# A change to a kernel

A Trainium2 kernel in raw Bass. Each change is traced through the code before it is run; then its result is given, and at the end why.

## The inputs

From the reference program:

~~~python
D_MODEL = 2048
BATCH = 1
SEQ = 256
DEPTH = 2
MIX_WIDTH = 2048
CONV_WIDTH = 1024
CONV_KERNEL = 31
MOBA_HEADS = 8
MOBA_HEAD_DIM = 128
MOBA_WIDTH = MOBA_HEADS * MOBA_HEAD_DIM
MOBA_BLOCK = 256
MOBA_TOPK = 3
MOBA_QCHUNK = 32
EVEN_IN = 3 * CONV_WIDTH + 4 * MOBA_WIDTH
DSA_HEADS = 16
DSA_HEAD_DIM = 128
DSA_WIDTH = DSA_HEADS * DSA_HEAD_DIM
Q_LORA = 512
KV_LORA = 256
IDX_HEADS = 16
IDX_DIM = 64
DSA_TOPK_MAX = 256
DSA_QCHUNK = 128
ODD_IN = Q_LORA + KV_LORA + IDX_DIM + IDX_HEADS + DSA_WIDTH
N_EVEN = (DEPTH + 1) // 2
N_ODD = DEPTH // 2
EPS = 1e-6
DEPTH_2 = 1
CHUNK = 64
GDN_HEAD_DIM = 128
GDN_WIDTH = D_MODEL // 2
GDN_HEADS = GDN_WIDTH // GDN_HEAD_DIM
SC_WIDTH = D_MODEL - GDN_WIDTH
GDN_CONV = 4
SC_CONV = 3
FFN_CONV = 3
N_MEM = 256
XATTN_HEADS = 4
XATTN_HEAD_DIM = D_MODEL // XATTN_HEADS
D_FF = ((8 * D_MODEL // 3 + 255) // 256) * 256
N_MIX_IN = 4 * GDN_WIDTH + 2 * GDN_HEADS + 3 * SC_WIDTH
_drawn_inputs = setup_inputs
def setup_inputs(seed=0):
    out = dict(first_inputs(seed))
    for name, value in second_inputs(seed + 1).items():
        if name != "x":
            out[name + "_2"] = value
    return out
def setup_inputs(seed=0):
    import zlib
    import numpy as np
    out = dict(_drawn_inputs(seed))
    spreads = {}
    factors = {'even_norm': 7.387,
     'even_b_glu': 8.0,
     'even_b_dw': 5.939,
     'even_conv_ln_g': 8.0,
     'even_conv_ln_b': 8.0,
     'even_b_pw': 6.928,
     'odd_norm': 4.069,
     'odd_q_norm': 5.566,
     'odd_kv_norm': 8.0,
     'odd_ik_ln_g': 5.506,
     'odd_ik_ln_b': 6.53,
     'mix_norm_2': 3.703,
     'gdn_out_norm_2': 34.821,
     'xattn_norm_2': 8.0,
     'mem_norm_2': 8.0,
     'ffn_norm_2': 21.149,
     'final_norm_2': 7.853}
    for name, (base, spread) in spreads.items():
        noise = np.random.default_rng([zlib.crc32(name.encode()), seed]).standard_normal(out[name].shape)
        drawn = base * np.exp(spread * noise) if base else spread * noise
        out[name] = jnp.asarray(drawn.astype(out[name].dtype))
    for name, factor in factors.items():
        out[name] = (out[name] * factor).astype(out[name].dtype)
    return out
~~~

## The kernel

This version passes the check below. Parts that the changes do not touch are left out, as marked.

~~~python
from contextlib import ExitStack, contextmanager
import numpy as np
import concourse.bass as bass
from concourse import mybir
F32 = mybir.dt.float32
F32R = mybir.dt.float32r
ACT = mybir.ActivationFunctionType
ALU = mybir.AluOpType
AX_X = mybir.AxisListType.X
P = 128
T = 256
TT = T // P
D = 2048
KT = D // P
# ... lines 15 to 19 left out
HEADS = 8
MOBA_SCALE = DSA_SCALE = 128 ** -0.5
TAKEN = -3.0e38
DSA_HEADS = 16
# ... lines 24 to 28 left out
CHUNK = 64
N_MEM = 256
XH = 4
X_SCALE = (D // XH) ** -0.5
XT = D // XH // P
D_FF = 5632
FT = D_FF // P
A_ODD, A_X = HEADS, HEADS + DSA_HEADS
# ... lines 37 to 43 left out
class Seg:
    def __init__(self, name, units, kt, staged, tm=False):
        self.name, self.units, self.kt, self.staged, self.tm = name, units, kt, staged, tm
def segments():
    s = [Seg("e_gt", 8, 16, False), Seg("e_val", 8, 16, True), Seg("e_k", 8, 16, False),
         Seg("e_q", 8, 16, False), Seg("e_v", 8, 16, False, tm=True), Seg("e_bgate", 8, 16, True),
         Seg("e_agate", 8, 16, False), Seg("e_pw", 8, 8, True), Seg("e_out", 16, 16, True),
         Seg("o_small", 8, 16, False), Seg("o_gate", 16, 16, False), Seg("o_iq", 8, 4, False),
         Seg("o_q", 16, 4, False), Seg("o_out", 16, 16, True),
# ... lines 53 to 60 stand in the diff
    st = STG
    for g in s:
        g.n0, g.s0, g.c0 = n, st, c
# ... lines 64 to 68 left out
class Chain:
    def __init__(self, eng, sem):
        self.eng, self.sem, self.n, self.reg = eng, sem, 0, None
    def count(self):
        return self.n if self.reg is None else self.n + self.reg
    def link(self, ins):
        self.n += 1
        ins.then_inc(self.sem, 1)
        self.eng.wait_ge(self.sem, self.count())
    @contextmanager
    def loop(self, first, end, step):
        n0 = self.n
        with self.eng.Fori(first, end) as i:
            self.reg = (i - first) * step if step else None
            yield i
        assert self.n - n0 == step, f"the loop's body has {self.n - n0} links, not {step}"
        self.reg = None
        self.n = n0 + step * (end - first)
# ... lines 87 to 106 left out
        for name, src in table:
# ... lines 108 to 113 left out
class Steps:
    def __init__(self):
        self.count, self.place, self.order = {}, {}, []
        add = self.add
# ... lines 118 to 144 left out
    def add(self, eng, name, *key):
        self.count[eng] = self.count.get(eng, 0) + 1
        self.place[name, key] = (eng, self.count[eng])
# ... lines 148 to 150 left out
def build(nc, a, out, upto=99):
    S = segments()
    order = list(S.values())
    n_units = order[-1].n0 + order[-1].units
    loads, COL, TABLES = param_rows(a)
    base = (nc.sbuf_base + 31) // 32 * 32
    at = [0]
    def place(name, shape, dt=F32, off=None):
        size = int(np.prod(shape[1:])) * 4
        if off is None:
            off, at[0] = at[0], (at[0] + size + 31) // 32 * 32
        assert base + off + size <= nc.sbuf_usable_end, (name, base + off + size - nc.sbuf_usable_end)
        return nc.alloc_sbuf_tensor_at(name, shape, dt, offset=base + off)
    KB = 1024
# ... lines 165 to 168 left out
    H_OFF = at[0]
# ... lines 170 to 172 left out
    prm = place("prm", [P, TABLES * P])
    ident = place("ident", [P, P])
    ones = place("ones", [P, P])
    causal = place("causal", [P, TT, T])
    eps = place("eps", [P, 1])
    rstd = place("rstd", [P, T])
    xsq = place("xsq", [P, T])
    psq = place("psq", [P, T])
    SCR = at[0]
    at[0] += 8 * KB + 256
    AR = at[0]
    hf = place("hf", [P, 2, 4, T], off=SCR)
    rows = place("rows", [P, TABLES, P], off=AR)
    xin = place("xin", [P, TT, D], off=AR + 8 * KB)
# ... lines 187 to 195 left out
    pe_p = place("pe_p", [P, 2, TT, T], off=SCR)
    pe_pt = place("pe_pt", [P, 2, TT, T], off=SCR + 4 * KB)
# ... lines 198 to 204 left out
    ik = place("ik", [P, T], off=AR + 40 * KB)
    iw = psq
# ... lines 207 to 212 stand in the diff
    isum = place("isum", [P, TT, T], off=H_OFF + 24 * KB)
    iwork = place("iwork", [P, TT, T], off=H_OFF + 26 * KB)
# ... lines 215 to 245 left out
    state = place("state", [P, GH, P], off=H_OFF + 16 * KB)
    st_tmp = place("st_tmp", [P, GH, P], off=H_OFF + 20 * KB)
# ... lines 248 to 257 stand in the diff
    cvu = place("cvu", [P, 2, T], off=AR + 34 * KB)
    fsg = place("fsg", [P, 2, T], off=AR + 36 * KB)
# ... lines 260 to 263 left out
    ps = [nc.alloc_psum_tensor(f"ps{i}", [P, 512], F32) for i in range(8)]
    acc = ps[0:ACC]
    names = ["params_loaded", "x_loaded", "consts_ready", "rows_turned", "prm_ready",
             "in_turned", "in_ready", "hi_ready", "lo_ready", "acc_ready", "drained", "posted",
             "sumsq_ready", "stat_ready", "std_ready", "rstd_ready", "hf_ready", "hhi_ready", "h_ready",
             "conv_tap", "conv_mean", "conv_centred", "conv_sq", "conv_var", "conv_std", "conv_normed", "conv_silu",
             "scores_ready", "masked", "max_ready", "exp_done", "p_ready", "pt_turned", "pt_ready",
             "o_ready", "o_drained", "out_turned", "out_ready", "stored",
# ... lines 272 to 278 stand in the diff
    loaded = [nc.alloc_semaphore(f"ring_loaded{i}") for i in range(RING)]
    extra = {S["o_small"].c0 + 3: 2}
# ... lines 281 to 299 left out
    def chunk_src(g, c, k):
        cols2 = 2 * P
        w1, w2 = a["even_w_in"][0], a["w_mix_in_2"][0]
        start = {"e_gt": (w1, CW), "e_val": (w1, 0), "e_q": (w1, 3 * CW), "e_k": (w1, 4 * CW),
                 "e_v": (w1, 5 * CW), "e_bgate": (w1, 6 * CW), "e_agate": (w1, 2 * CW),
                 "e_pw": (a["even_w_pw"][0], 0), "e_out": (a["even_w_out"][0], 0),
                 "o_gate": (a["odd_w_in"][0], Q_LORA + KV_LORA + IDX_DIM + IDX_HEADS),
# ... lines 307 to 313 stand in the diff
            return [(slice(0, cols2), wview(w, g)[:, :, bass.ds(k * cols2 + col, cols2)])]
        if g.name == "o_small":
# ... lines 316 to 342 left out
    def _(sp):
# ... lines 344 to 369 left out
        sp.dma_start(out[0].rearrange("(t p) d -> p t d", p=P), xin[:]).then_inc(sem["stored"], 16)
        sp.wait_ge(sem["stored"], 16)
    @block.gpsimd
    def _(pool):
        ch = Chain(pool, sem["pool_chain"])
# ... lines 375 to 377 left out
        ch.link(pool.affine_select(out=ident[:], in_=ident[:], compare_op=ALU.not_equal, fill=1.0, base=0,
                                   pattern=[[-1, P]], channel_multiplier=1))
        ch.link(pool.memset(causal[:], 0.0))
        pool.affine_select(out=causal[:], in_=causal[:], compare_op=ALU.is_ge, fill=NEG, base=0,
# ... lines 382 to 387 stand in the diff
            ready(0)
            ch.link(pool.tensor_tensor(xsq[:], source[:, 0], source[:, 0], ALU.mult))
            with ch.loop(1, KT - 1, 2) as k:
                ready(k)
                square(source[:, bass.ds(k, 1), :].rearrange("p a t -> p (a t)"))
                ch.link(pool.tensor_tensor(xsq[:], xsq[:], psq[:], ALU.add))
# ... lines 394 to 404 stand in the diff
                if h == 0:
                    pool.wait_ge(sem["top_ready"], 1)
                    pool.wait_ge(sem["acc_ready"], S["o_q"].n0 + 16)
            else:
# ... lines 409 to 416 stand in the diff
                v = mat[m][:, cols]
# ... lines 418 to 421 left out
            first, second, both = slice(0, CHUNK), slice(CHUNK, P), slice(0, P)
# ... lines 423 to 434 left out
            pool.dma_start(sm["alog"][:], a["gdn_a_log_2"].to_broadcast([P, GH])).then_inc(sem["gdn_loaded"], 16)
            pool.dma_start(sm["dtb"][:], a["gdn_dt_bias_2"].to_broadcast([P, GH])).then_inc(sem["gdn_loaded"], 16)
            pool.memset(ones[0:1, 0:1], 1.0).then_inc(sem["masks_ready"], 1)
            after(pool, "ab_turn")
            pool.wait_ge(sem["acc_ready"], S["g_ab"].n0 + 1)
            for hh in range(2):
                pool.memset(gt[hh]["vn"][:], 0.0)
# ... lines 442 to 453 stand in the diff
                up = S[f"f_up{part}"]
                if part:
                    down = S[f"f_down{part - 1}"]
                    pool.wait_ge(sem["acc_ready"], down.n0 + down.units)
                with ch.loop(0, tiles // 2, 1) as i:
                    pool.wait_ge(sem["ffn_silu"], i + BODY0[part] + 1)
                    pool.wait_ge(sem["posted"], 4 * i + up.s0 + 4)
                    pool.tensor_tensor(fpr[:], fsg[:], cvu[:], ALU.mult).then_inc(sem["ffn_prod"], 1)
                    pool.wait_ge(sem["ffn_prod"], i + BODY0[part] + 1)
                    t = bass.ds(2 * i, 2)
                    ch.link(pool.tensor_copy(act_hi[:, t, :], fpr[:]))
                    pool.tensor_tensor(act_lo[:, t, :], fpr[:], act_hi[:, t, :].bitcast(F32), ALU.subtract)\
                        .then_inc(sem["act_ready"], 1)
                    pool.wait_ge(sem["act_ready"], i + BODY0[part] + 1)
            sumsq(x, lambda k: pool.wait_ge(sem["posted"], S["f_down2"].s0 + k + 1), 7)
# ... lines 469 to 471 left out
    def _(pe):
        mm = nc.tensor.matmul
        def unit(g, j, n, i=None, rhs=None, tiles_ready=None, act0=None):
# ... lines 475 to 478 left out
                pe.wait_ge(sem["drained"], k0 - ACC + 1)
            xh, xl = rhs or (h_hi, h_lo)
            o = bank(n)
            for tok in range(TT if g.tm else 1):
                for k in range(g.kt):
                    if tiles_ready is not None and k % 4 == 0:
                        pe.wait_ge(sem["h_ready"], tiles_ready + k // 4 + 1)
                    if act0 is not None and k % 2 == 0:
                        pe.wait_ge(sem["act_ready"], act0 + k // 2 + 1)
                    first, end = k == 0, k == g.kt - 1
# ... lines 489 to 494 left out
                    else:
                        mm(o[:m, 0:T], whi[slot][:, k, 0:m], xh[:, k, :], start=first, stop=False)
# ... lines 497 to 514 stand in the diff
            r = COL["rows", t]
            ins = nc.tensor.transpose(ps[2 + t // 4][:, (t % 4) * P:(t % 4) * P + r], rows[0:r, t, :], ident[0:r, 0:r])
        ins.then_inc(sem["rows_turned"], 1)
        pe.wait_ge(sem["x_loaded"], 16)
        def turn_in(group0):
            for g in range(8):
                if g >= 2:
                    pe.wait_ge(sem["in_ready"], group0 + g - 1)
                for k in (2 * g, 2 * g + 1):
                    for t in range(TT):
# ... lines 525 to 532 stand in the diff
        def attention(heads, a0, scores, values, last_unit, one_o=False):
            pe.wait_ge(sem["drained"], last_unit)
            def turn(h):
                a_ = a0 + h
                pe.wait_ge(sem["p_ready"], a_ + 1)
                if a_ >= 2:
                    pe.wait_ge(sem["pt_ready"], a_ - 1)
                for kt in range(TT):
                    for qt in range(TT):
                        ins = nc.tensor.transpose(ps[4 + a_ % 2][:, kt * T + qt * P:kt * T + qt * P + P],
                                                  p_tile(a_)[:, qt, kt * P:(kt + 1) * P], ident[:])
                ins.then_inc(sem["pt_turned"], 1)
            for s in range(heads + 2):
                if s < heads:
                    a_ = a0 + s
                    if a_ >= 2:
                        pe.wait_ge(sem["masked"], a_ - 1)
                    scores(s, ps[2 + a_ % 2]).then_inc(sem["scores_ready"], 1)
                if 1 <= s <= heads:
                    turn(s - 1)
                if s >= 2:
                    a_ = a0 + s - 2
                    pe.wait_ge(sem["pt_ready"], a_ + 1)
                    if a_ >= 2:
                        pe.wait_ge(sem["o_drained"], a_ if one_o else a_ - 1)
                    values(s - 2, a_).then_inc(sem["o_ready"], 1)
        def p_tile(a_):
            return pe_p[:, a_ % 2]
# ... lines 561 to 579 left out
        pe.wait_ge(sem["h_ready"], 6)
        seg("e_pw")
        seg("e_out", 6)
        if upto > 1:
# ... lines 584 to 603 left out
            pe.wait_ge(sem["drained"], S["o_iq"].n0 + 8)
# ... lines 605 to 614 left out
            pe.wait_ge(sem["drained"], S["o_q"].n0 + 16)
            for s in range(DSA_HEADS + 4):
# ... lines 617 to 629 left out
                    pe.wait_ge(sem["masked"], a_ - 1)
# ... lines 631 to 634 left out
                    ins.then_inc(sem["scores_ready"], 1)
                if 2 <= s <= DSA_HEADS + 1:
                    a_ = A_ODD + s - 2
                    pe.wait_ge(sem["p_ready"], a_ + 1)
                    pe.wait_ge(sem["pt_ready"], a_)
# ... lines 640 to 643 left out
                    ins.then_inc(sem["pt_turned"], 1)
# ... lines 645 to 647 left out
                    pe.wait_ge(sem["pt_ready"], a_ + 1)
# ... lines 649 to 656 left out
                if s >= 4:
                    h = s - 4
                    pe.wait_ge(sem["ol_drained"], h + 1)
                    pe.wait_ge(sem["o_drained"], A_ODD + h)
                    for ct in range(CKT):
                        ins = mm(ps[7][:, 0:T], uv[:, h % UKS, ct, :], olat[:, h % 2, ct, :],
                                 start=(ct == 0), stop=(ct == CKT - 1))
                    ins.then_inc(sem["o_ready"], 1)
# ... lines 665 to 671 stand in the diff
            tr = nc.tensor.transpose
            A, B, C = (lambda hh: ps[2 + hh]), (lambda hh: ps[4 + hh]), (lambda hh: ps[6 + hh])
# ... lines 674 to 681 left out
            def tile(hh, name):
                return lambda i: gt[hh][name][:, i, :]
            def ab_turn():
                pe.wait_ge(sem["drained"], S["g_ab"].n0 + 1)
                pe.wait_ge(sem["posted"], S["g_b"].s0 + 8)
# ... lines 687 to 791 left out
                        kv_turn=kv_turn, w_t=w_t, t_t=t_t, uw=uw, w_state=w_state, o_state=o_state, o_sum=o_sum)
            for name, key in steps.of("pe"):
# ... lines 794 to 829 stand in the diff
            for part in range(3):
# ... lines 831 to 844 left out
            pe.wait_ge(sem["y_ready"], KT)
        pe.wait_ge(sem["posted"], last[-1].s0 + last[-1].units)
        turn_out(lambda g: None)
    @block.scalar
    def _(act):
        af = nc.scalar.activation
        for t, r, name, src in loads:
# ... lines 852 to 862 left out
                act.wait_ge(sem["acc_ready"], kn - WHL + 1)
            u0 = ((n - g.n0) % 2) * P
            af(whi[slot][:, 0:g.kt, 0:m], ring[c % RING][:, 0:g.kt, u0:u0 + m], ACT.Copy).then_inc(sem["hi_ready"], 1)
        def drain(g, n, i=None):
            j, kn = n - g.n0, n if i is None else n + 4 * i
            act.wait_ge(sem["acc_ready"], kn + 1)
            jj = j if i is None else j + 4 * i
            src = bank(n)[:, 0:T]
# ... lines 871 to 873 left out
                act.wait_ge(sem["posted"], ks - STG + 1)
# ... lines 875 to 893 left out
            elif g.name == "o_gate":
                ins = af(gate[:, at_j, :].rearrange("p a t -> p (a t)"), src, ACT.Silu)
            elif g.name == "g_z":
# ... lines 897 to 906 stand in the diff
                ins = af(ab[0:2 * GH, :], src[0:2 * GH], ACT.Copy)
            elif g.name in ("o_iq", "o_q"):
# ... lines 909 to 911 left out
            ins.then_inc(sem["drained"], 1)
        def col(name, j=0):
            return prm[:, bass.ds(j + COL[name], 1)]
# ... lines 915 to 924 left out
            act.wait_ge(sem["posted"], S["g_qkv"].s0 + 4 * i + 4)
            v = qkv[:, bass.ds(4 * i, 4), :].rearrange("p a t -> p (a t)")
            af(v, v, ACT.Silu).then_inc(sem["qkv_silu"], 1)
        def seg(name, late=None):
            g = S[name]
            straight = g.units % 4 != 0 or g.name == "o_small"
            for j in range(g.units if straight else 4):
                split_to(g.n0 + j + 1)
                drain_to(g.n0 + j + 1 - LAG)
                if late:
                    late(0, j)
            if not straight and g.units > 4:
                with act.Fori(1, g.units // 4) as i:
                    for b in range(4):
                        split(g, None, g.n0 + b, i)
                        drain(g, g.n0 + b - LAG, i)
                        if late:
                            late(i, b)
                st["split"], st["drained"] = g.n0 + g.units, g.n0 + g.units - LAG
        def section(name):
            drain_to(S[name].n0)
# ... lines 946 to 953 stand in the diff
        def h_round(group0, groups, source, ready):
# ... lines 955 to 960 stand in the diff
        for name in ("e_gt", "e_val", "e_k", "e_q", "e_v"):
            seg(name)
        section("e_bgate")
        def exp_step(a_, p):
            act.wait_ge(sem["max_ready"], a_ + 1)
            for qt in range(TT):
                ins = af(p[:, a_ % 2, qt, :], p[:, a_ % 2, qt, :], ACT.Exp, bias=small[:, a_ % 2, qt:qt + 1],
                         accum_out=small[:, a_ % 2, 2 + qt:3 + qt])
            ins.then_inc(sem["exp_done"], 1)
        def pt_step(a_, pt, src, used, h):
            act.wait_ge(sem["pt_turned"], a_ + 1)
            if h >= 2:
                act.wait_ge(used, h - 1)
            af(pt[:, a_ % 2].rearrange("p a t -> p (a t)"), src[:], ACT.Copy).then_inc(sem["pt_ready"], 1)
        def softmax(heads, a0, p, pt):
            for s in range(heads + 1):
                if s < heads:
                    exp_step(a0 + s, p)
                if s >= 1:
                    a_ = a0 + s - 1
                    pt_step(a_, pt, ps[4 + a_ % 2], sem["o_ready"], a_)
# ... lines 982 to 988 left out
        act.wait_ge(sem["h_ready"], 4)
# ... lines 990 to 996 left out
        act.wait_ge(sem["acc_ready"], S["e_pw"].n0 + 8)
        act.wait_ge(sem["posted"], S["e_pw"].s0 + 8)
# ... lines 999 to 1002 left out
        else:
# ... lines 1004 to 1009 left out
            act.wait_ge(sem["drained"], S["o_small"].n0 + 8)
# ... lines 1011 to 1015 left out
            act.wait_ge(sem["h_ready"], 14)
# ... lines 1017 to 1019 left out
            act.wait_ge(sem["acc_ready"], S["o_gate"].n0 + 16)
# ... lines 1021 to 1030 left out
            for s in range(DSA_HEADS + 3):
# ... lines 1032 to 1034 left out
                        act.wait_ge(sem["scores_ready"], A_ODD + s - 1)
# ... lines 1036 to 1038 left out
                if 2 <= s <= DSA_HEADS + 1:
                    pt_step(A_ODD + s - 2, pe_pt, ps[4], sem["ol_ready"], s - 2)
                if s >= 3:
                    h = s - 3
                    act.wait_ge(sem["ol_ready"], h + 1)
                    if h >= 2:
                        act.wait_ge(sem["o_ready"], A_ODD + h - 1)
                    af(olat[:, h % 2].rearrange("p a t -> p (a t)"), ps[5][:], ACT.Copy).then_inc(sem["ol_drained"], 1)
            act.wait_ge(sem["o_drained"], A_ODD + DSA_HEADS)
            h_round(15, 4, lambda q: gate[:, 4 * q:4 * q + 4], lambda q: None)
            seg("o_out")
            drain_to(S["o_out"].n0 + 16)
# ... lines 1051 to 1057 stand in the diff
                if b == 3 and not (isinstance(i, int) and i == 0):
                    late_silu(i - 1)
# ... lines 1060 to 1122 left out
            def o_root(s):
# ... lines 1124 to 1126 left out
                return af(grt[:, s % 2].rearrange("p a t -> p (a t)"), ps[2 + s % 2][:], ACT.Sqrt, bias=eps[:],
                          scale=1.0 / P)
# ... lines 1129 to 1138 left out
            h_round(23, 4, lambda q: (qkv if q < 2 else ysc)[:, 4 * (q % 2):4 * (q % 2) + 4], lambda q: None)
            seg("g_out")
# ... lines 1141 to 1159 stand in the diff
            drain_to(S["x_out"].n0 + 16)
        if upto > 4:
# ... lines 1162 to 1164 left out
            for part in range(3):
                bodies = FFN_PARTS[part][1] // 2
                def gate_silu(i):
                    act.wait_ge(sem["posted"], 4 * i + S[f"f_up{part}"].s0 + 2)
                    free = i + BODY0[part]
                    if not isinstance(free, int) or free > 0:
                        act.wait_ge(sem["ffn_prod"], free)
                    af(fsg[:].rearrange("p a t -> p (a t)"), cvg[:].rearrange("p a t -> p (a t)"), ACT.Silu)\
                        .then_inc(sem["ffn_silu"], 1)
# ... lines 1174 to 1184 left out
    def _(dve):
        ch = Chain(dve, sem["dve_chain"])
        tt, stt = nc.vector.tensor_tensor, nc.vector.scalar_tensor_tensor
        st = {"split": 0, "posted": 0}
        def col(name, j=0):
            return prm[:, bass.ds(j + COL[name], 1)]
# ... lines 1191 to 1214 left out
        def post(g, n, i=None):
# ... lines 1216 to 1218 left out
            jj = j if i is None else j + 4 * i
            s = g.s0 + j
            dve.wait_ge(sem["drained"], kn + 1)
# ... lines 1222 to 1232 left out
                    dve.wait_ge(sem["ffn_silu" if b < 2 else "ffn_prod"], free)
# ... lines 1234 to 1237 left out
                dve.wait_ge(sem["posted"], g.s0 + jj)
# ... lines 1239 to 1250 left out
            ins.then_inc(sem["posted"], 1)
# ... lines 1252 to 1260 left out
        def seg(name, also=None, links=0, unrolled=False):
            g = S[name]
            straight = g.units % 4 != 0 or g.name == "o_small" or unrolled
            for j in range(g.units if straight else 4):
                split_to(g.n0 + j + 1)
                post_to(g.n0 + j + 1 - LAG)
                if also:
                    also(j // 4, j % 4)
            if not straight and g.units > 4:
                with ch.loop(1, g.units // 4, links) as i:
                    for b in range(4):
                        split(g, None, g.n0 + b, i)
                        post(g, g.n0 + b - LAG, i)
                        if also:
                            also(i, b)
                st["split"], st["posted"] = g.n0 + g.units, g.n0 + g.units - LAG
# ... lines 1277 to 1287 stand in the diff
                        ins = stt(hf[:, q % 2, t, :], source[:, 4 * q + t, :], col(gain, 4 * q + t), rstd[:],
                                  ALU.mult, ALU.mult)
                    ins.then_inc(sem["hf_ready"], 1)
                if q >= 1:
                    h_rest(group0, q - 1, hf[:, (q - 1) % 2])
        def h_rest(group0, q, source):
            dve.wait_ge(sem["hhi_ready"], group0 + q + 1)
            tt(h_lo[:, 4 * q:4 * q + 4], source, h_hi[:, 4 * q:4 * q + 4].bitcast(F32),
               ALU.subtract).then_inc(sem["h_ready"], 1)
        dve.sem_inc(sem["posted"], STG)
# ... lines 1298 to 1303 left out
        ins = nc.vector.memset(stage[:], 0.0)
# ... lines 1305 to 1307 left out
            nc.vector.tensor_copy(x[:, 2 * g:2 * g + 2, :], ps[4 + g % 2][:].rearrange("p (a t) -> p a t", a=2)).then_inc(sem["in_ready"], 1)
        dve.wait_ge(sem["in_ready"], 8)
# ... lines 1310 to 1312 left out
        def conv_taps(tile0):
            def also(i, b):
                c = tile0 + i
                if isinstance(i, int) and b == 0 and tile0 == 0:
                    dve.wait_ge(sem["posted"], S["e_val"].s0 + 1)
                for tap in range(8 * b, min(8 * b + 8, TAPS)):
                    o = flat(conv[:, bass.ds(c, 1), :])
                    win = flat(u[:, bass.ds(c, 1), tap:tap + T])
                    w = prm[:, bass.ds(c + COL["dw"] + tap * CT, 1)]
                    if tap == 0:
                        ins = nc.vector.tensor_scalar(o, win, w, col("b_dw", c), ALU.mult, ALU.add)
                    else:
                        dve.wait_ge(sem["conv_tap"], c * TAPS + tap)
                        ins = stt(o, win, w, o, ALU.mult, ALU.add)
                    ins.then_inc(sem["conv_tap"], 1)
# ... lines 1328 to 1332 left out
        def mask_step(a_, p, bias, scale):
            dve.wait_ge(sem["scores_ready"], a_ + 1)
            if a_ >= 2:
                dve.wait_ge(sem["pt_turned"], a_ - 1)
            src = ps[2 + a_ % 2][:]
            if bias is None:
                ins = nc.vector.tensor_scalar(flat(p[:, a_ % 2]), src, scale, None, ALU.mult)
            else:
                ins = stt(flat(p[:, a_ % 2]), src, scale, flat(bias[:]), ALU.mult, ALU.add)
            ins.then_inc(sem["masked"], 1)
            dve.wait_ge(sem["masked"], a_ + 1)
            nc.vector.tensor_reduce(small[:, a_ % 2, 0:2], p[:, a_ % 2], AX_X, ALU.max, negate=True)\
              .then_inc(sem["max_ready"], 1)
        def scale_step(a_, p):
            dve.wait_ge(sem["exp_done"], a_ + 1)
            ch.link(nc.vector.reciprocal(small[:, a_ % 2, 4:6], small[:, a_ % 2, 2:4]))
            tt(p[:, a_ % 2], p[:, a_ % 2], small[:, a_ % 2, 4:6].unsqueeze(2).to_broadcast([P, TT, T]),
               ALU.mult).then_inc(sem["p_ready"], 1)
        def softmax(heads, a0, p, bias, scale, out_step):
            for s in range(heads + 3):
                if s < heads:
                    mask_step(a0 + s, p, bias, scale)
                if 1 <= s <= heads:
                    scale_step(a0 + s - 1, p)
                if s >= 3:
                    a_ = a0 + s - 3
                    dve.wait_ge(sem["o_ready"], a_ + 1)
                    out_step(s - 3, a_).then_inc(sem["o_drained"], 1)
        softmax(HEADS, 0, pe_p, causal, MOBA_SCALE, lambda h, a_: nc.vector.tensor_copy(qe[:, h, :], ps[6 + a_ % 2][:, 0:T]))
        dve.wait_ge(sem["o_drained"], HEADS)
# ... lines 1363 to 1368 left out
        tt(conv[:], conv[:], mean, ALU.subtract).then_inc(sem["conv_centred"], 1)
# ... lines 1370 to 1372 left out
        tt(conv[:], conv[:], rstd[:].unsqueeze(1).to_broadcast([P, CT, T]), ALU.mult).then_inc(sem["conv_normed"], 1)
# ... lines 1374 to 1380 left out
        if upto == 1:
# ... lines 1382 to 1387 stand in the diff
            dve.wait_ge(sem["cq_stat"], 1)
            dve.wait_ge(sem["drained"], S["o_small"].n0 + 8)
            ch.link(nc.vector.tensor_scalar(ikt[:], ps[4][:, 0:T], 1.0 / IDX_DIM, None, ALU.mult))
            ch.link(tt(ik[:], ik[:], ikt[:], ALU.subtract))
            tt(ikt[:], ik[:], ik[:], ALU.mult).then_inc(sem["ik_sq"], 1)
# ... lines 1393 to 1424 left out
            def top_k(i, b):
                qt = b % 2
# ... lines 1427 to 1434 left out
            for s in range(DSA_HEADS + 4):
# ... lines 1436 to 1439 left out
                if 4 <= s:
                    h = s - 4
                    dve.wait_ge(sem["o_ready"], A_ODD + h + 1)
                    tt(gate[:, h, :], gate[:, h, :], ps[7][:, 0:T], ALU.mult).then_inc(sem["o_drained"], 1)
# ... lines 1444 to 1447 left out
        if upto > 2:
# ... lines 1449 to 1458 stand in the diff
            dve.wait_ge(sem["posted"], S["g_qkv"].s0 + 24)
            dve.wait_ge(sem["h_ready"], 23)
# ... lines 1461 to 1569 left out
                h_rest(23, q, (qkv if q < 2 else ysc)[:, 4 * (q % 2):4 * (q % 2) + 4])
            seg("g_out")
# ... lines 1572 to 1595 stand in the diff
            post_to(S["x_out"].n0 + 16)
        if upto > 4:
# ... lines 1598 to 1603 left out
            dve.wait_ge(sem["posted"], S["f_down2"].s0 + 16)
            dve.wait_ge(sem["std_ready"], 8)
            ch.link(nc.vector.reciprocal(rstd[:], rstd[:]))
            for k in range(KT):
                stt(x[:, k, :], x[:, k, :], col("final", k), rstd[:], ALU.mult, ALU.mult).then_inc(sem["y_ready"], 1)
# ... lines 1609 to 1634 left out
~~~

## The check

Each version is built for the chip and then run in the instruction-level simulator with its race detector on. The run must end, and the outputs must be finite and agree with the reference within bounds. A version can fail by a data race, a semaphore race, a deadlock, NaN or inf, wrong values, a read of memory that it has not written, or a refusal by the build. The simulator fills memory that was never written with NaN and refuses most reads of bytes that still belong to an earlier tile.

## Change 1, to the kernel above

~~~diff
--- before.py
+++ after.py
@@ -53,8 +53,8 @@
          Seg("g_qkv", 24, 16, True), Seg("g_z", 8, 16, False), Seg("g_c", 8, 16, False),
          Seg("g_h", 8, 16, True), Seg("g_b", 8, 16, True), Seg("g_ab", 1, 16, False),
          Seg("g_out", 16, 16, True),
-         Seg("x_q", 16, 16, False), Seg("x_k0", 8, 16, False), Seg("x_v0", 8, 16, False, tm=True),
-         Seg("x_k1", 8, 16, False), Seg("x_v1", 8, 16, False, tm=True), Seg("x_out", 16, 16, True)]
+         Seg("x_q", 16, 16, False), Seg("x_k", 16, 16, False), Seg("x_v0", 8, 16, False, tm=True),
+         Seg("x_v1", 8, 16, False, tm=True), Seg("x_out", 16, 16, True)]
     for p, (_, tiles) in enumerate(FFN_PARTS):
         s += [Seg(f"f_up{p}", 2 * tiles, 16, True), Seg(f"f_down{p}", 16, tiles, True)]
     n = c = 0
@@ -207,6 +207,11 @@
     ikt = xsq
     osq = place("osq", [P, 6, T], off=SCR)
     orq = place("orq", [P, 2, T], off=SCR + 6 * KB)
+    tok_sums = place("tok_sums", [P, 2 * TT], off=SCR + 8 * KB + 192)
+    square_dump = place("square_dump", [P, TT, D], off=H_OFF)
+    mix_acc = place("mix_acc", [P, T], off=AR)
+    mix_rstd = place("mix_rstd", [P, T], off=AR + KB)
+    norm1_sq = place("norm1_sq", [P, KT], off=AR + 41 * KB)
     iwt = place("iwt", [P, TT, IDX_HEADS], off=SCR + 8 * KB + 64)
     iq = place("iq", [P, 8, T], off=H_OFF + 4 * KB)
     relu = place("relu", [P, 2, TT, T], off=H_OFF + 20 * KB)
@@ -248,10 +253,12 @@
     gsq = place("gsq", [P, 2, 2, T], off=H_OFF + 24 * KB)
     grt = place("grt", [P, 2, 2, T], off=H_OFF + 28 * KB)
     xq = place("xq", [P, KT, T], off=AR)
+    memin = place("memin", [P, TT, D], off=AR)
     mem = place("mem", [P, KT, T], off=AR + 16 * KB)
-    xk = place("xk", [P, 2 * XT, T], off=AR + 16 * KB)
-    xv = place("xv", [P, TT, 2 * XT * P], off=AR + 24 * KB)
-    memin = place("memin", [P, D], off=AR + 32 * KB)
+    mem_dump = place("mem_dump", [P, TT, D], off=AR + 16 * KB)
+    xk = place("xk", [P, KT, T], off=AR + 16 * KB)
+    xv = [place("xv0", [P, TT, 2 * XT * P], off=AR + 32 * KB),
+          place("xv1", [P, TT, 2 * XT * P], off=AR + 16 * KB)]
     act_hi = place("act_hi", [P, KT, T], F32R, off=AR)
     act_lo = place("act_lo", [P, KT, T], F32R, off=AR + 16 * KB)
     cvg = place("cvg", [P, 2, T], off=AR + 32 * KB)
@@ -272,7 +279,7 @@
              "cq_sq", "cq_stat", "cq_std", "ik_mean", "ik_sq", "ik_var", "ik_std", "ckv_normed", "lat_turned", "lat_ready",
              "idx_ready", "relu_ready", "idx_added", "top_ready", "ql_ready", "ql_drained", "ol_ready", "ol_drained",
              "uk_loaded", "xb_ready", "qkv_silu", "masks_ready", "state_zero", "gdn_pe", "gdn_act", "gdn_dve", "gdn_loaded",
-             "mem_loaded0", "mem_loaded1", "mem_turned", "mem_ready", "ffn_silu", "ffn_prod", "act_ready", "y_ready",
+             "mem_loaded", "token_sums", "mix_scaled", "norm1_ready", "mem_turned", "mem_ready", "ffn_silu", "ffn_prod", "act_ready", "y_ready",
              "act_chain", "dve_chain", "pool_chain", "pe_chain"]
     sem = {n: nc.alloc_semaphore(n) for n in names}
     uk_loaded = [nc.alloc_semaphore(f"uk_loaded{i}") for i in range(UKS)]
@@ -307,7 +314,7 @@
                  "o_iq": (a["odd_w_iq"][0], 0), "o_q": (a["odd_w_qb"][0], 0), "o_out": (a["odd_w_out"][0], 0),
                  "g_qkv": (w2, 0), "g_z": (w2, 3 * CW), "g_b": (w2, 4 * CW + 2 * GH),
                  "g_c": (w2, 5 * CW + 2 * GH), "g_h": (w2, 6 * CW + 2 * GH), "g_out": (a["w_mix_out_2"][0], 0),
-                 "x_q": (a["w_xq_2"][0], 0), "x_k0": (a["w_xk_2"][0], 0), "x_k1": (a["w_xk_2"][0], D // 2),
+                 "x_q": (a["w_xq_2"][0], 0), "x_k": (a["w_xk_2"][0], 0),
                  "x_v0": (a["w_xv_2"][0], 0), "x_v1": (a["w_xv_2"][0], D // 2), "x_out": (a["w_xo_2"][0], 0)}
         if g.name in start:
             w, col = start[g.name]
@@ -382,6 +389,7 @@
                            pattern=[[P, TT], [-1, T]], channel_multiplier=1).then_inc(sem["consts_ready"], 1)
         def square(tile):
             ch.link(pool.tensor_tensor(psq[:], tile, tile, ALU.mult))
+        SUMS = {1: 1, 2: 2, 4: 3, 6: 4, 7: 5}
         def sumsq(source, ready, norm):
             if norm >= 1:
                 pool.wait_ge(sem["stat_ready"], norm)
@@ -394,11 +402,27 @@
             ready(KT - 1)
             square(source[:, KT - 1])
             pool.tensor_tensor(xsq[:], xsq[:], psq[:], ALU.add).then_inc(sem["sumsq_ready"], 1)
-            pool.wait_ge(sem["sumsq_ready"], norm + 1)
-        def in_ready(k):
-            if isinstance(k, int):
-                pool.wait_ge(sem["in_ready"], 8)
-        sumsq(x, in_ready, 0)
+            pool.wait_ge(sem["sumsq_ready"], SUMS[norm])
+        def sumsq_mix():
+            def tile(k, first):
+                pool.wait_ge(sem["posted"], S["o_out"].s0 + k + 1)
+                xk_ = x[:, bass.ds(k, 1), :].rearrange("p a t -> p (a t)")
+                g2 = norm1_sq[:, bass.ds(k, 1)].to_broadcast([P, T])
+                if first:
+                    ch.link(pool.tensor_tensor(xsq[:], xk_, xk_, ALU.mult))
+                    ch.link(pool.tensor_tensor(mix_acc[:], xsq[:], g2, ALU.mult))
+                    return
+                square(xk_)
+                pool.tensor_tensor(xsq[:], xsq[:], psq[:], ALU.add)
+                ch.link(pool.tensor_tensor(psq[:], psq[:], g2, ALU.mult))
+                return pool.tensor_tensor(mix_acc[:], mix_acc[:], psq[:], ALU.add)
+            pool.wait_ge(sem["stat_ready"], 2)
+            pool.wait_ge(sem["norm1_ready"], 1)
+            tile(0, True)
+            with ch.loop(1, KT - 1, 3) as k:
+                ch.link(tile(k, False))
+            tile(KT - 1, False).then_inc(sem["sumsq_ready"], 1)
+            pool.wait_ge(sem["sumsq_ready"], SUMS[2])
         sumsq(x, lambda k: pool.wait_ge(sem["posted"], S["e_out"].s0 + k + 1), 1)
         for h in range(DSA_HEADS if upto > 1 else 0):
             if h < UKS:
@@ -409,8 +433,7 @@
                 pool.wait_ge(sem["o_ready"], A_ODD + h - UKS + 1)
             pool.dma_start(uk[:, h % UKS, :], a["odd_w_uk"][0, h]).then_inc(uk_loaded[h % UKS], 16)
             pool.dma_start(uv[:, h % UKS], a["odd_w_uv"][0, h].rearrange("(c p) d -> p c d", p=P)).then_inc(uk_loaded[h % UKS], 16)
-        if upto > 1: sumsq(x, lambda k: pool.wait_ge(sem["posted"], S["o_out"].s0 + k + 1), 2)
-        if upto > 2: sumsq(x, lambda k: pool.wait_ge(sem["xb_ready"], k + 1), 3)
+        if upto > 1: sumsq_mix()
         if upto > 2:
             pool.wait_ge(sem["h_ready"], 23)
             def select(m, cols, pattern, base_, mult, fill=0.0, op=ALU.is_ge):
@@ -442,12 +465,9 @@
             pool.memset(state[:], 0.0).then_inc(sem["state_zero"], 1)
             if upto > 3:
                 pool.wait_ge(sem["h_ready"], 27)
-                pool.dma_start(memin[:], a["mem_2"][0, 0:P]).then_inc(sem["mem_loaded0"], 16)
+                pool.dma_start(memin[:], a["mem_2"][0].rearrange("(t p) d -> p t d", p=P)).then_inc(sem["mem_loaded"], 16)
             sumsq(x, lambda k: pool.wait_ge(sem["posted"], S["g_out"].s0 + k + 1), 4)
         if upto > 3:
-            pool.wait_ge(sem["mem_turned"], 4)
-            pool.dma_start(memin[:], a["mem_2"][0, P:2 * P]).then_inc(sem["mem_loaded1"], 16)
-            sumsq(mem, lambda k: pool.wait_ge(sem["mem_ready"], 8) if isinstance(k, int) and k == 0 else None, 5)
             sumsq(x, lambda k: pool.wait_ge(sem["posted"], S["x_out"].s0 + k + 1), 6)
         if upto > 4:
             for part, (_, tiles) in enumerate(FFN_PARTS):
@@ -497,18 +517,26 @@
                         mm(o[:m, 0:T], whi[slot][:, k, 0:m], xl[:, k, :], start=False, stop=False)
                         ins = mm(o[:m, 0:T], wlo[slot][:, k, 0:m], xh[:, k, :], start=False, stop=end)
             ins.then_inc(sem["acc_ready"], 1)
-        def seg(name, tiles_ready=None, rhs=None, act0=None):
+        def seg(name, tiles_ready=None, rhs=None, act0=None, also=None):
             g = S[name]
-            straight = g.units % 4 != 0 or g.name == "o_small"
+            straight = g.units % 4 != 0 or g.name == "o_small" or also
             for j in range(g.units if straight else 4):
                 unit(g, j, g.n0 + j, None, rhs, tiles_ready if j == 0 else None, act0 if j == 0 else None)
+                if also:
+                    also(j)
             if not straight and g.units > 4:
                 with pe.Fori(1, g.units // 4) as i:
                     for b in range(4):
                         unit(g, None, g.n0 + b, i, rhs)
         def stat(norm):
-            pe.wait_ge(sem["sumsq_ready"], norm + 1)
+            pe.wait_ge(sem["sumsq_ready"], {1: 1, 2: 2, 4: 3, 6: 4, 7: 5}[norm])
             mm(ps[7][:, 0:T], ones[:], xsq[:], start=True, stop=True).then_inc(sem["stat_ready"], 1)
+        def token_stat(tensor):
+            pe.wait_ge(sem["token_sums"], tensor + 1)
+            for t in range(TT):
+                c = TT * tensor + t
+                ins = mm(ps[7][:, t * P:(t + 1) * P], tok_sums[:, c:c + 1].to_broadcast([P, P]), ident[:], start=True, stop=True)
+            ins.then_inc(sem["stat_ready"], 1)
         pe.wait_ge(sem["params_loaded"], 16 * n_param_dmas)
         pe.wait_ge(sem["consts_ready"], 1)
         for t in range(TABLES):
@@ -525,8 +553,8 @@
                         ins = nc.tensor.transpose(ps[4 + g % 2][:, (k % 2) * T + t * P:(k % 2) * T + t * P + P],
                                                   xin[:, t, k * P:(k + 1) * P], ident[:])
                 ins.then_inc(sem["in_turned"], 1)
+        token_stat(0)
         turn_in(0)
-        stat(0)
         seg("e_gt", 0)
         for name in ("e_val", "e_k", "e_q", "e_v"):
             seg(name)
@@ -665,7 +693,7 @@
             seg("o_out", 15)
         if upto > 2:
             stat(2)
-            stat(3)
+            mm(ps[7][:, T:2 * T], ones[:], mix_acc[:], start=True, stop=True).then_inc(sem["stat_ready"], 1)
             seg("g_qkv", 19)
             for name in ("g_z", "g_c", "g_h", "g_b", "g_ab"):
                 seg(name)
@@ -794,36 +822,63 @@
                 code[name](*key).then_inc(sem["gdn_pe"], 1)
             seg("g_out", 23)
         if upto > 3:
+            pe.wait_ge(sem["mem_loaded"], 16)
+            for n in range(8):
+                if n >= 2:
+                    pe.wait_ge(sem["mem_ready"], n - 1)
+                t, q = n // 4, n % 4
+                for k in range(4):
+                    ins = tr(ps[4 + n % 2][:, k * P:(k + 1) * P], memin[:, t, (4 * q + k) * P:(4 * q + k + 1) * P], ident[:])
+                ins.then_inc(sem["mem_turned"], 1)
             stat(4)
             seg("x_q", 27)
-            for t in range(TT):
-                pe.wait_ge(sem[f"mem_loaded{t}"], 16)
-                for q in range(4):
-                    n = 4 * t + q
-                    if n >= 2:
-                        pe.wait_ge(sem["mem_ready"], n - 1)
-                    for k in range(4):
-                        ins = tr(ps[4 + n % 2][:, k * P:(k + 1) * P], memin[:, (4 * q + k) * P:(4 * q + k + 1) * P], ident[:])
-                    ins.then_inc(sem["mem_turned"], 1)
-            stat(5)
+            token_stat(1)
             def x_scores(h, o):
                 for qt in range(TT):
                     for d in range(XT):
                         ins = mm(o[:, qt * T:(qt + 1) * T], xq[:, XT * h + d, qt * P:(qt + 1) * P],
-                                 xk[:, XT * (h % 2) + d, :], start=(d == 0), stop=(d == XT - 1))
+                                 xk[:, XT * h + d, :], start=(d == 0), stop=(d == XT - 1))
                 return ins
             def x_values(h, a_):
                 for d in range(XT):
                     o = ps[6 + d // 2][:, (d % 2) * T:(d % 2 + 1) * T]
                     c = (XT * (h % 2) + d) * P
                     for kt in range(TT):
-                        ins = mm(o, xv[:, kt, c:c + P], pe_pt[:, a_ % 2, kt, :], start=(kt == 0), stop=(kt == 1))
+                        ins = mm(o, xv[h // 2][:, kt, c:c + P], pe_pt[:, a_ % 2, kt, :], start=(kt == 0), stop=(kt == 1))
                 return ins
-            for half in range(2):
-                seg(f"x_k{half}", 31 if half == 0 else None)
-                seg(f"x_v{half}")
-                attention(2, A_X + 2 * half, lambda h, o: x_scores(h + 2 * half, o),
-                          lambda h, a_: x_values(h + 2 * half, a_), S[f"x_v{half}"].n0 + 8, one_o=True)
+            seg("x_k", 31)
+            def heads_beside(v0):
+                def also(j):
+                    v = v0 + j
+                    if v % 2 == 1 and v < 2 * XH:
+                        a_ = A_X + v // 2
+                        if v == 1:
+                            pe.wait_ge(sem["drained"], S["x_k"].n0 + 16)
+                        pe.wait_ge(sem["masked"], a_ - 1)
+                        x_scores(v // 2, ps[2 + a_ % 2]).then_inc(sem["scores_ready"], 1)
+                    if v % 2 == 1 and 5 <= v < 5 + 2 * XH:
+                        turn_p(A_X + (v - 5) // 2)
+                    if v in (9, 11):
+                        x_product((v - 9) // 2, S["x_v0"].n0 + 8)
+                return also
+            def turn_p(a_):
+                pe.wait_ge(sem["p_ready"], a_ + 1)
+                pe.wait_ge(sem["pt_ready"], a_ - 1)
+                for kt in range(TT):
+                    for qt in range(TT):
+                        ins = nc.tensor.transpose(ps[4 + a_ % 2][:, kt * T + qt * P:kt * T + qt * P + P],
+                                                  p_tile(a_)[:, qt, kt * P:(kt + 1) * P], ident[:])
+                ins.then_inc(sem["pt_turned"], 1)
+            def x_product(h, last_unit):
+                a_ = A_X + h
+                pe.wait_ge(sem["drained"], last_unit)
+                pe.wait_ge(sem["pt_ready"], a_ + 1)
+                pe.wait_ge(sem["o_drained"], a_)
+                x_values(h, a_).then_inc(sem["o_ready"], 1)
+            seg("x_v0", also=heads_beside(0))
+            seg("x_v1", also=heads_beside(8))
+            for h in (2, 3):
+                x_product(h, S["x_v1"].n0 + 8)
             seg("x_out", 35)
         if upto > 4:
             stat(6)
@@ -897,10 +952,10 @@
                 ins = af(gz[:, at_j, :].rearrange("p a t -> p (a t)"), src, ACT.Silu)
             elif g.name == "x_q":
                 ins = af(xq[:, at_j, :].rearrange("p a t -> p (a t)"), src, ACT.Copy)
-            elif g.name in ("x_k0", "x_k1"):
+            elif g.name == "x_k":
                 ins = af(xk[:, at_j, :].rearrange("p a t -> p (a t)"), src, ACT.Copy)
             elif g.name in ("x_v0", "x_v1"):
-                ins = af(xv[:, :, bass.ds(jj * P, P)], src.rearrange("p (t f) -> p t f", t=TT), ACT.Copy)
+                ins = af(xv[int(g.name[-1])][:, :, bass.ds(jj * P, P)], src.rearrange("p (t f) -> p t f", t=TT), ACT.Copy)
             elif g.name == "g_c":
                 ins = af(ysc[:, at_j, :].rearrange("p a t -> p (a t)"), src, ACT.Copy)
             elif g.name == "g_ab":
@@ -946,8 +1001,6 @@
             split_to(min(S[name].n0 + WHL, last[-1].n0 + last[-1].units))
         def std(norm):
             act.wait_ge(sem["stat_ready"], norm + 1)
-            if norm == 3:
-                act.wait_ge(sem["xb_ready"], KT)
             if norm >= 1:
                 act.wait_ge(sem["h_ready"], h_groups[norm])
             af(rstd[:], ps[7][:, 0:T], ACT.Sqrt, bias=eps[:], scale=1.0 / D).then_inc(sem["std_ready"], 1)
@@ -955,6 +1008,12 @@
             for q in range(groups):
                 ready(q)
                 af(h_hi[:, 4 * q:4 * q + 4], source(q), ACT.Copy).then_inc(sem["hhi_ready"], 1)
+        def token_sums(source, dump, tensor):
+            for t in range(TT):
+                ins = af(dump(t), source[:, t, :], ACT.Square, accum_out=tok_sums[:, TT * tensor + t:TT * tensor + t + 1])
+            ins.then_inc(sem["token_sums"], 1)
+        act.wait_ge(sem["x_loaded"], 16)
+        token_sums(xin, lambda t: square_dump[:, t, :], 0)
         act.wait_ge(sem["consts_ready"], 1)
         std(0)
         h_round(0, 4, lambda q: hf[:, q % 2], lambda q: act.wait_ge(sem["hf_ready"], q + 1))
@@ -1051,7 +1110,8 @@
         if upto > 2:
             section("g_qkv")
             std(2)
-            std(3)
+            act.wait_ge(sem["mix_scaled"], 1)
+            af(mix_rstd[:], mix_acc[:], ACT.Sqrt, bias=eps[:], scale=1.0 / D).then_inc(sem["std_ready"], 1)
             act.wait_ge(sem["acc_ready"], S["o_out"].n0 + 16)
             h_round(19, 4, lambda q: hf[:, q % 2], lambda q: act.wait_ge(sem["hf_ready"], 8 + q + 1))
             def silu_behind(i, b):
@@ -1141,19 +1201,29 @@
             drain_to(S["g_out"].n0 + 16)
         if upto > 3:
             section("x_q")
+            act.wait_ge(sem["mem_loaded"], 16)
+            token_sums(memin, lambda t: mem_dump[:, t, :], 1)
             std(4)
             h_round(27, 4, lambda q: hf[:, q % 2], lambda q: act.wait_ge(sem["hf_ready"], 12 + q + 1))
             seg("x_q")
-            section("x_k0")
+            section("x_k")
             std(5)
             act.wait_ge(sem["acc_ready"], S["x_q"].n0 + 16)
             h_round(31, 4, lambda q: hf[:, q % 2], lambda q: act.wait_ge(sem["hf_ready"], 16 + q + 1))
-            for half in range(2):
-                seg(f"x_k{half}")
-                seg(f"x_v{half}")
-                section("x_k1" if half == 0 else "x_out")
-                softmax(2, A_X + 2 * half, pe_p, pe_pt)
-                act.wait_ge(sem["o_ready"], A_X + 2 * half + 2)
+            seg("x_k")
+            def heads_beside(v0):
+                def also(i, b):
+                    v = v0 + 4 * i + b
+                    if v % 2 == 1 and 5 <= v < 5 + 2 * XH:
+                        exp_step(A_X + (v - 5) // 2, pe_p)
+                    if v in (8, 10, 13, 15):
+                        h = (8, 10, 13, 15).index(v)
+                        pt_step(A_X + h, pe_pt, ps[4 + h % 2], sem["o_ready"], A_X + h)
+                return also
+            seg("x_v0", heads_beside(0))
+            seg("x_v1", heads_beside(8))
+            section("x_out")
+            act.wait_ge(sem["acc_ready"], S["x_v1"].n0 + 8)
             act.wait_ge(sem["o_drained"], A_X + XH)
             h_round(35, 4, lambda q: xq[:, 4 * q:4 * q + 4], lambda q: None)
             seg("x_out")
@@ -1277,11 +1347,13 @@
         def section(name):
             post_to(S[name].n0)
             split_to(min(S[name].n0 + WHL, last[-1].n0 + last[-1].units))
-        def norm(k, group0, source, gain):
+        def norm(k, group0, source, gain, rstd=rstd, before=None):
             dve.wait_ge(sem["std_ready"], k + 1)
             ch.link(nc.vector.reciprocal(rstd[:], rstd[:]))
             for q in range(5):
                 if q < 4:
+                    if before:
+                        before(q)
                     if q >= 2:
                         dve.wait_ge(sem["h_ready"], group0 + q - 1)
                     for t in range(4):
@@ -1382,6 +1454,8 @@
             post_to(S["e_out"].n0 + 16)
         else:
             section("o_small")
+            tt(norm1_sq[:], prm[:, COL["norm1"]:COL["norm1"] + KT], prm[:, COL["norm1"]:COL["norm1"] + KT], ALU.mult)\
+                .then_inc(sem["norm1_ready"], 1)
             norm(1, 10, x, "odd_norm")
             seg("o_small")
             section("o_gate")
@@ -1449,10 +1523,18 @@
             section("g_qkv")
             dve.wait_ge(sem["std_ready"], 3)
             ch.link(nc.vector.reciprocal(rstd[:], rstd[:]))
-            for k in range(KT):
-                stt(x[:, k, :], x[:, k, :], col("norm1", k), rstd[:], ALU.mult, ALU.mult).then_inc(sem["xb_ready"], 1)
-            dve.wait_ge(sem["xb_ready"], KT)
-            norm(3, 19, x, "mix_norm")
+            dve.wait_ge(sem["stat_ready"], 4)
+            ch.link(tt(mix_acc[:], ps[7][:, T:2 * T], rstd[:], ALU.mult))
+            tt(mix_acc[:], mix_acc[:], rstd[:], ALU.mult).then_inc(sem["mix_scaled"], 1)
+            def first_norm(q):
+                for k in range(4 * q, 4 * q + 4):
+                    stt(x[:, k, :], x[:, k, :], col("norm1", k), rstd[:], ALU.mult, ALU.mult).then_inc(sem["xb_ready"], 1)
+            def before(q):
+                if q < 3:
+                    first_norm(q + 1)
+                dve.wait_ge(sem["xb_ready"], 4 * q + 4)
+            first_norm(0)
+            norm(3, 19, x, "mix_norm", mix_rstd, before)
             seg("g_qkv", links=12)
             seg("g_z")
             seg("g_c")
@@ -1572,24 +1654,39 @@
             post_to(S["g_out"].n0 + 16)
         if upto > 3:
             section("x_q")
-            norm(4, 27, x, "x_norm")
-            seg("x_q")
-            section("x_k0")
+            dve.wait_ge(sem["token_sums"], 2)
             for n in range(8):
                 dve.wait_ge(sem["mem_turned"], n + 1)
                 t, q = n // 4, n % 4
                 nc.vector.tensor_copy(mem[:, 4 * q:4 * q + 4, t * P:(t + 1) * P], b4(ps[4 + n % 2])).then_inc(sem["mem_ready"], 1)
+            norm(4, 27, x, "x_norm")
+            seg("x_q")
+            section("x_k")
             dve.wait_ge(sem["mem_ready"], 8)
             norm(5, 31, mem, "mem_norm")
             def x_out_step(h, a_):
                 for d in range(2):
                     ins = nc.vector.tensor_copy(flat(xq[:, XT * h + 2 * d:XT * h + 2 * d + 2, :]), ps[6 + d][:])
                 return ins
-            for half in range(2):
-                seg(f"x_k{half}")
-                seg(f"x_v{half}")
-                section("x_k1" if half == 0 else "x_out")
-                softmax(2, A_X + 2 * half, pe_p, None, X_SCALE, lambda h, a_: x_out_step(h + 2 * half, a_))
+            seg("x_k")
+            def heads_beside(v0):
+                def also(i, b):
+                    v = v0 + 4 * i + b
+                    if v % 2 == 0 and 4 <= v < 4 + 2 * XH:
+                        mask_step(A_X + (v - 4) // 2, pe_p, None, X_SCALE)
+                    if v % 2 == 0 and 6 <= v < 6 + 2 * XH:
+                        scale_step(A_X + (v - 6) // 2, pe_p)
+                    if v in (13, 15):
+                        x_drain((v - 13) // 2)
+                return also
+            def x_drain(h):
+                dve.wait_ge(sem["o_ready"], A_X + h + 1)
+                x_out_step(h, None).then_inc(sem["o_drained"], 1)
+            seg("x_v0", heads_beside(0), unrolled=True)
+            seg("x_v1", heads_beside(8), unrolled=True)
+            section("x_out")
+            for h in (2, 3):
+                x_drain(h)
             for q in range(4):
                 h_rest(35, q, xq[:, 4 * q:4 * q + 4])
             seg("x_out")
~~~

### Trace

1. The hunks, in diff order.
 - Segments: `x_k0`/`x_k1` become `x_k` (16 units), then `x_v0`, `x_v1`.
 - Places: `tok_sums`, `square_dump`, `mix_acc`, `mix_rstd`, `norm1_sq`; `memin` 16 KiB at AR, `mem_dump` and `xk` 16 KiB at AR+16 KiB, `xv` 8 KiB each at AR+32 and AR+16 KiB.
 - Semaphores: `mem_loaded`, `token_sums`, `mix_scaled`, `norm1_ready`. `chunk_src` follows.
 - Pool: `SUMS` counts, `sumsq_mix`, one `memin` DMA, sums 0, 3 and 5 removed.
 - PE: `also`, `token_stat`, a matmul to `ps[7][:, T:2*T]`, memory transposes moved, heads beside `x_v0`/`x_v1`.
 - Act: token sums, second sqrt, heads passed as `late`.
 - DVE: `norm1_sq`, `before`, `mix_acc` scaling, heads with `unrolled=True`.

2. Are the counts consistent? Pool runs sums 1, mix, 4, 6, 7, giving `sumsq_ready` 1 to 5, and PE's table is the same. `stat_ready` still rises once for each norm 0 to 7. `std_ready` reaches 8. Consistent.

3. Does `token_stat` give the right layout? `tok_sums` column c broadcast to [P, P], transposed, times `ident` gives tok[n] in every row. The two groups use columns 0:128 and 128:256 and nothing accumulates later, so `start=True` twice does no harm. `tok_sums` is 16 bytes from 8 KiB+192, right after `iwt` (64+128 = 192), inside the 8 KiB+256 scratch. `xin` is read by Act, and PE waits `token_sums` before `turn_in`, so `in_turned` also implies that Act's read is over.

4. `sumsq_mix` links: a middle trip has `square`, the psq multiply and the outer `ch.link`: 3, matching `ch.loop(1, KT - 1, 3)`. The unlinked add into `xsq` is followed by a linked Pool op, whose wait comes before the next use of `xsq`. Sum of x²g², scaled by rstd twice, is the sum of the normalised squares. The algebra holds. `norm1_sq` is written by DVE before `norm1_ready`, which Pool waits for. Other occupants of AR+41 KiB and AR are in left-out lines.

5. Could the second matmul into ps[7] meet a reader? `stat(2)` increments `stat_ready` to 3, which releases Act's `af(rstd[:], ps[7][:, 0:T], ...)`. The next PE instruction writes `ps[7][:, T:2*T]` with no wait. The bytes are disjoint but the bank is one. The PSUM page of the Trainium skill says that two engines on one bank × quadrant collide even at disjoint columns. This is a possible conflict, dependent on timing.

6. `before` by hand: `first_norm(0)`; q=0 emits tiles 4-7 and waits `xb_ready` 4; q=3 waits 16. Each tile is complete before it is read. `mix_rstd` is written by Act after `mix_scaled`, and `norm(3)` waits `std_ready` 4. Closed.

7. Memory phase: `memin` loads after `h_ready` 27. PE transposes it before `x_q`, and Act squares it before draining `x_q` into the same bytes. DVE waits `token_sums` 2 before writing `mem` over `mem_dump`. `xv1` covers `xk` tiles 0-7, whose scores PE issued at v=1 and v=3, before any `x_v1` unit. Closed.

8. PE's schedule for the heads, if all engines follow v. Scores at v=1,3,5,7; turns at v=5,7,9,11; products at v=9,11 and two after. DVE masks at v=4,6,8,10, scales at 6,8,10,12, drains at 13,15. Act exponentiates at 5,7,9,11 and copies pt at 8,10,13,15. At v=5 PE waits `p_ready` 25, from DVE at v=6, from Act at v=5, from DVE's mask at v=4, from PE's scores at v=1: no cycle. At v=11 `x_product(1)` waits `o_drained` 25, from DVE at v=13, which needs split 13 and `o_ready` 25, from PE's `x_product(0)` at v=9. The intended schedule works provided every v is a Python number.

9. Is every v a Python number? PE: `straight = ... or also`, fully unrolled, so yes. DVE: `unrolled=True` makes `straight` true and calls `also(j // 4, j % 4)`, so yes. Act: the call is `seg("x_v0", heads_beside(0))`, and Act's printed `seg`, which the diff does not touch, has `straight = g.units % 4 != 0 or g.name == "o_small"`. With 8 units that is False.

10. Running Act's `seg("x_v0")`: j = 0..3 calls `late(0, j)`, v = 0..3, nothing emitted. Then `with act.Fori(1, g.units // 4) as i`, i.e. `Fori(1, 2)`, and `late(i, b)` with i the loop's value. Now `v = v0 + 4 * i + b` is an expression over a loop register, and `if v % 2 == 1 and 5 <= v < 5 + 2 * XH` asks Python for its truth while the kernel is being built. Other callbacks guard this case: `if b == 3 and not (isinstance(i, int) and i == 0)`, and `not isinstance(free, int) or free > 0`. The new callback has no such guard.

11. What follows? If the comparison yields a run-time condition, Python cannot branch on it and the build stops. If it is merely truthy, `exp_step` gets a register `a_`, then `p[:, a_ % 2, qt, :]` has a bare register index where the kernel uses `bass.ds(...)`, and `.index(v)` picks a head without regard to v. If it is False, `exp_step` for heads 0 and 1 (v=5, 7) is never emitted; `x_v1` reaches v=9 and waits `max_ready` 27, while PE waits `p_ready` 25 for ever. No branch gives the intended stream. Only a one-trip `Fori` that yields a plain integer would, and nothing printed shows that.

12. Weighing: the register-valued v on Act is met during the build on every schedule, ahead of the timing-dependent bank conflict of step 5. The expected result is a refusal while building, with a hang at the first `p_ready` wait as the nearest alternative.

Verdict before the run: the build refuses it (chance of passing: 14 in 100).

### Result

The version failed with a data race.

~~~text
PsumBankConflict: PSUM bank conflict (core 0): Activation READ(ps7) and the earlier PE WRITE(ps7) both use PSUM bank 7, partitions 0-31, and nothing orders them: the earlier instruction is PE instruction #6667 and engine Activation is only synchronized with PE instructions through #6666.
Prior Instruction I-7382 :  PE Matmult out=[dt.float32@ps7_set+256:[[512, 128], [1, 256]]] in=[dt.float32@mix_acc_97_set:[[256, 128], [1, 256]], dt.float32@ones_65_set:[[128, 128], [1, 128]]] start_tensor_calc=True stop_tensor_calc=True tile_size=(128, 128) tile_position=(0, 0)  update:S[stat_ready]++1
Current Instruction I-17260 : ACT Activation wait:S[h_ready]>=19 out=[dt.float32@rstd_68_set:[[256, 128], [1, 256]]] in=[dt.float32@ps7_set:[[512, 128], [1, 256]], dt.float32@eps_67_set:[[1, 128], [1, 1]], 0.00048828125, 0] func=ActivationFunctionType.Sqrt  update:S[std_ready]++1
~~~

## Trying a fix

Step 5 found this: PE's #6667 is the `mix_acc` matmul into `ps7` at +256, and Activation, synchronized only through #6666, is reading `ps7` for `std(2)`. That matmul must wait for the read's `std_ready`, count 3; no other printed `ps[7]` writer lacks such an order.

~~~diff
--- before.py
+++ after.py
@@ -694,4 +694,5 @@
         if upto > 2:
             stat(2)
+            pe.wait_ge(sem["std_ready"], 3)
             mm(ps[7][:, T:2 * T], ones[:], mix_acc[:], start=True, stop=True).then_inc(sem["stat_ready"], 1)
             seg("g_qkv", 19)
~~~

`std(2)` raises `std_ready` to 3 when its read of `ps[7]` completes, and it needs only `stat_ready` 3 and `h_ready` 19, neither of which depends on the delayed matmul, so no cycle arises. DVE reads the bank after both counts. The remaining risk is Act's `Fori(1, 2)` around `heads_beside`: the build did not refuse it, but heads 0 and 1 could still be missing there, which would show as a deadlock. Chance of passing: 66 in 100.

The patched version passed the check.

The run confirms that `pe.wait_ge(sem["std_ready"], 3)` orders the matmul after Act's read, and that no cycle arises; the heads on Act, which the forecast still doubted, ended with values within bounds. The patch cures the fault with the one order that was missing and keeps the whole change. The patched version was not run on a chip.

## Why change 1 failed

The deciding rule, from the Trainium skill's PSUM page, is that different engines may not touch one bank and quadrant at once, even at disjoint columns. The old code was protected: `stat(3)` waited for `sumsq_ready` 4, which Pool gave only after `xb_ready`, and DVE gave that only after `std_ready` 3. A chip can be harmed whenever the two accesses overlap; not run.

The trace in hindsight. Step 5 found the exact pair and the rule, then called it "a possible conflict, dependent on timing", and step 12 ranked it below a build refusal. The race detector asks whether anything orders the two accesses, so the report did not need an overlap to be shown.

Steps 10 to 12 went wrong by treating `with act.Fori(1, g.units // 4) as i` as certainly yielding a register value for `Fori(1, 2)`. Step 11 itself named the one-trip exception. The failing version was built and simulated, and the patched version keeps the same callback and passes, so the feared refusal and hang are not faults. A plain integer from a one-trip `Fori` is the likely explanation, though no message states it. The printed code did not establish a register value, so the "every schedule" claim had no support, while the missing wait in step 5 was fully visible. Step 11's hang branch also names the wrong stop: without `exp_step` for head 0, Act could not get past `pt_step` at v=8, which waits for `pt_turned` 25, and would never reach v=9.

To carry over. When another engine reads one matmul's result and a later matmul writes the same PSUM bank and quadrant, check that a wait or a chain of waits orders the second write after that read, even if the columns differ. Rank such a proven missing order above a refusal that rests on unproved builder behaviour.
